# Modulated transformer layer: gated FFN, attention plus retention, gated FFN, final norm

A Trainium2 kernel in raw Bass, and a series of changes to it. Each change is traced through the code, then its result is given.

The kernel walks ten phases whose weight chunks the sync queue streams through a ring of four slots. The Scalar engine copies each chunk into `whi`, the Vector engine subtracts to get `wlo`, and the Tensor engine forms three products per tile into PSUM banks 0–3 for a body's first group and 4–7 for its second. In an UP body Scalar writes Silu of the first group into `s1`, Vector multiplies it by the second group into `s3`, and both split `s3` into the high and low halves of `hid`. After the IN phase, `heads`, `retention` and `attention` run the mixer on scratch buffers `s0` to `s3` and spare banks. Counted semaphores and each engine's own queue order the work; for some dependences between two Vector instructions the helper `then` raises and awaits `dve_step`.

## The inputs

The reference program's inputs, by name, type and shape:

~~~text
x: float32 [1, 256, 2048]
c: float32 [1, 2048]
w_ada: float32 [1, 2048, 18432]
b_ada: float32 [1, 18432]
g_ffn1: float32 [1, 2048]
w1_gate: float32 [1, 2048, 5632]
w1_up: float32 [1, 2048, 5632]
w1_down: float32 [1, 5632, 2048]
g_mix: float32 [1, 2048]
w_in: float32 [1, 2048, 6144]
w_out: float32 [1, 2048, 2048]
g_ffn2: float32 [1, 2048]
w2_gate: float32 [1, 2048, 5632]
w2_up: float32 [1, 2048, 5632]
w2_down: float32 [1, 5632, 2048]
g_final: float32 [2048]
~~~

## The kernel

This version passes the check below.

~~~python
from contextlib import ExitStack
import numpy as np
import concourse.bass as bass
import concourse.mybir as mybir
F32 = mybir.dt.float32
F32R = mybir.dt.float32r
ALU = mybir.AluOpType
ACT = mybir.ActivationFunctionType
AX = mybir.AxisListType
P = 128
T = 256
D = 2048
DT = D // P
FF = 5632
GW = 512
NT = GW // P
KC = 2
CH = KC * GW
RING = 4
SETS = 2
HEADS = 8
DH = 128
DK = 64
MIX_IN = 6144
EPS = 1e-6
ATT_SCALE = DH ** -0.5
RET_SCALE = DK ** -0.5
NEG = -1.0e30
FA = 6
FB = FF // GW - FA
ADA_CHUNKS = DT // KC
ADA_STEPS = DT
ACC = 8
AQ, AK, AV, RQ, RK, RV, RG = 0, 8, 16, 24, 28, 32, 40
NORM_PARTS = 4
class Phase:
    def __init__(self, kind, bodies, kt, ada, reduce, norm=None):
        self.kind, self.bodies, self.ada, self.reduce, self.norm = kind, bodies, ada, reduce, norm
        self.group_chunks = kt // KC
        self.chunks = 2 * self.group_chunks
UP, DOWN, IN, OUT = "up", "down", "in", "out"
PHASES = [
    Phase(UP, FA, DT, 1, True, norm=0), Phase(DOWN, 2, FA * NT, 1, False),
    Phase(UP, FB, DT, 1, True), Phase(DOWN, 2, FB * NT, 2, True),
    Phase(IN, MIX_IN // GW // 2, DT, 1, True, norm=1), Phase(OUT, 2, DT, 2, True),
    Phase(UP, FA, DT, 0, False, norm=2), Phase(DOWN, 2, FA * NT, 0, False),
    Phase(UP, FB, DT, 0, False), Phase(DOWN, 2, FB * NT, 0, False),
]
MIX = 4
ADA_FIRST = 2 * D // GW
ADA_MIX = 1
def plan():
    rows, c, g, a, h, r = [], 0, 0, ADA_FIRST, 0, 0
    for i, p in enumerate(PHASES):
        rows.append((c, g, a, h, r))
        c += p.chunks * p.bodies
        g += 2 * p.bodies
        a += p.ada * p.bodies + (ADA_MIX if i == MIX else 0)
        h += p.bodies if p.kind == UP else 0
        r += 2 * p.bodies if p.kind in (DOWN, OUT) else 0
    rows.append((c, g, a, h, r))
    return [list(x) for x in zip(*rows)]
CHUNK0, GROUP0, ADA0, HID0, RES0 = plan()
NORM_AT = [i for i, p in enumerate(PHASES) if p.norm is not None] + [len(PHASES)]
REDUCED = [ADA_FIRST]
for _i, _p in enumerate(PHASES):
    REDUCED.append(ADA0[_i + 1] if _p.reduce else REDUCED[-1])
assert ADA0[-1] == 9 * D // GW and all(p.chunks % RING == 0 for p in PHASES)
assert all(ADA0[i + 1] - REDUCED[i] <= ACC for i in range(len(PHASES)))
def reductions(i):
    return 1 + sum(p.reduce for p in PHASES[:i + 1])
TABLE = [("ident", P), ("ones_mean", P), ("ones_col", 2), ("rotate", P), ("cos", T), ("sin", T),
         ("mask", 3 * P), ("count", 3 * P), ("decay", HEADS * T)]
def tables():
    i = np.arange(P)
    part = {"ident": np.eye(P), "ones_mean": np.full((P, P), 1.0 / D), "ones_col": np.ones((P, 2))}
    rotate = np.zeros((P, P))
    rotate[i[1::2], i[0::2]] = -1.0
    rotate[i[0::2], i[1::2]] = 1.0
    part["rotate"] = rotate
    angle = np.repeat(np.float32(1.0) / (np.float32(10000.0) ** np.linspace(0, 1, DK // 2, dtype=np.float32)), 2)
    theta = (angle[i % DK][:, None] * np.arange(T, dtype=np.float32)[None, :]).astype(np.float64)
    part["cos"], part["sin"] = np.cos(theta), np.sin(theta)
    dist = np.concatenate([i[:, None] - i[None, :], i[:, None] + P - i[None, :], i[:, None] - i[None, :]], 1)
    count = sum(((dist >= 0) & (dist <= window) & (dist % dilation == 0)).astype(float)
                for window, dilation in ((128, 1), (512, 4), (2048, 16)))
    part["mask"], part["count"] = np.where(count > 0, 0.0, NEG), count
    far = np.arange(T)[None, :] - i[:, None]
    log_g = np.log(1.0 - 2.0 ** (-5.0 - np.arange(HEADS)))
    part["decay"] = np.concatenate(
        [np.where(far >= 0, np.exp(np.maximum(far, 0) * lg) * RET_SCALE, 0.0) for lg in log_g], 1)
    return np.concatenate([part[n] for n, _ in TABLE], 1).astype(np.float32)
def build(nc, x_in_t, c_in_t, w_ada, b_ada_t, gains_t, w_all, table_t, out_t):
    with ExitStack() as ctx:
        def sb(name, shape, dt=F32):
            return ctx.enter_context(nc.sbuf_tensor(name, shape, dt))
        def sem(name):
            return ctx.enter_context(nc.semaphore(name))
        xs = sb("residual", [P, DT, T])
        xsp = sb("x_split", [P, DT, 2 * T], F32R)
        raw = sb("w_raw", [P, RING, CH])
        whi = sb("w_hi", [P, RING, CH], F32R)
        wlo = sb("w_lo", [P, RING, CH], F32R)
        araw = sb("ada_raw", [P, RING, CH])
        acc = sb("ada_acc", [P, ACC, GW])
        s0 = sb("scratch0", [P, NT, T])
        s1 = sb("scratch1", [P, NT, T])
        s2 = sb("scratch2", [P, NT, T])
        s3 = sb("scratch3", [P, NT, T])
        tab = sb("table", [P, table_t.shape[1]])
        ada = sb("ada", [P, 9 * DT])
        gain = sb("gains", [P, 4, DT])
        scl = sb("mod_scale", [P, DT])
        gate = sb("res_gate", [P, DT])
        cc = sb("cond", [P, 2, DT])
        credit = sb("credit", [P, 7])
        rms = s1[:, 2, :]
        var = s1[:, 3, 0:6 * HEADS].rearrange("p (a n) -> p a n", a=3)
        mv = s1[:, 3, 64:64 + 4 * HEADS].rearrange("p (n a) -> p n a", a=2)
        stats = s1[:, 3, 128:140].rearrange("p (n a) -> p n a", n=2)
        mx = sb("score_max", [P, 2, 2])
        nmx = sb("neg_max", [P, 2, 2])
        den = sb("den", [P, 2, 2])
        rden = sb("rden", [P, 2, 2])
        HID_BYTES = FA * NT * 2 * T * 4
        assert HID_BYTES == (MIX_IN // P) * T * 4
        top = (nc.sbuf_usable_end - HID_BYTES) // 32 * 32
        assert nc.sbuf_base <= top, (nc.sbuf_base, top)
        hid = nc.alloc_sbuf_tensor_at("hidden", [P, FA * NT, 2 * T], F32R, offset=top)
        proj = nc.alloc_sbuf_tensor_at("projections", [P, MIX_IN // P, T], F32, offset=top)
        ps = ctx.enter_context(nc.psum_tensor("banks", [P, 8, 512], F32))
        tb, at = {}, 0
        for name, n in TABLE:
            tb[name] = tab[:, at:at + n]
            at += n
        ident, ones_mean, ones_col, rotate = tb["ident"], tb["ones_mean"], tb["ones_col"], tb["rotate"]
        cos, sin, mask, count = tb["cos"], tb["sin"], tb["mask"], tb["count"]
        const_in = sem("const_in")
        x_loaded = sem("x_loaded")
        raw_in = [sem(f"raw_in{i}") for i in range(RING)]
        ada_in = [sem(f"ada_in{i}") for i in range(RING)]
        hi_ready = sem("hi_ready")
        lo_ready = sem("lo_ready")
        w_free = sem("w_free")
        ada_step = sem("ada_step")
        in_kept = sem("in_kept")
        silu_ready = sem("silu_ready")
        hid_f32 = sem("hid_f32")
        hid_hi = sem("hid_hi")
        hid_ready = sem("hid_ready")
        res_step = sem("res_step")
        c_ready = sem("c_ready")
        ada_sum = sem("ada_sum")
        ada_out = sem("ada_out")
        sq_ready = sem("sq_ready")
        part_ready = sem("part_ready")
        mean_ready = sem("mean_ready")
        inv_ready = sem("inv_ready")
        rms_ready = sem("rms_ready")
        scl_ready = sem("scl_ready")
        xn_ready = sem("xn_ready")
        mod_f32 = sem("mod_f32")
        mod_hi = sem("mod_hi")
        mod_ready = sem("mod_ready")
        dve_step = sem("dve_step")
        act_step = sem("act_step")
        v_turned = sem("v_turned")
        v_kept = sem("v_kept")
        g_silu = sem("g_silu")
        rot_done = sem("rot_done")
        rot_kept = sem("rot_kept")
        ra_done = sem("ra_done")
        ra_kept = sem("ra_kept")
        ro_done = sem("ro_done")
        ro_kept = sem("ro_kept")
        var_ready = sem("var_ready")
        std_ready = sem("std_ready")
        ro_norm = sem("ro_norm")
        rt_done = sem("rt_done")
        y_f32 = sem("y_f32")
        y_hi = sem("y_hi")
        y_ready = sem("y_ready")
        sc_done = sem("sc_done")
        sc_masked = sem("sc_masked")
        max_ready = sem("max_ready")
        exp_ready = sem("exp_ready")
        p_ready = sem("p_ready")
        pt_done = sem("pt_done")
        pt_kept = sem("pt_kept")
        ao_done = sem("ao_done")
        out_ready = sem("out_ready")
        out_stored = sem("out_stored")
        block = ctx.enter_context(nc.Block())
        def ahead_range(i, peeled):
            return range(PHASES[i].chunks - (RING if peeled else 0))
        def ahead(i, it, j):
            p = PHASES[i]
            return (it * p.chunks + (CHUNK0[i] + RING + j),
                    it * (p.chunks // RING) + (CHUNK0[i] + RING + j) // RING)
        def group_end(i, it, g):
            p = PHASES[i]
            return it * p.chunks + (RING + CHUNK0[i] + (g + 1) * p.group_chunks)
        def spread(total, j, n):
            return range(total * j // n, total * (j + 1) // n)
        def att_buf(s, h):
            flat = s[:, :, :].rearrange("p a t -> p (a t)")
            return flat[:, (h % 2) * 512:(h % 2) * 512 + 3 * P]
        def run_phases(eng, body, after):
            for i, p in enumerate(PHASES):
                last = i == len(PHASES) - 1
                with eng.Fori(0, p.bodies - 1 if last else p.bodies) as it:
                    body(i, p, it, False)
                if last:
                    body(i, p, p.bodies - 1, True)
                after(i, p)
        @block.sync
        def _(sp):
            def ada_chunk(group, k):
                sp.wait_ge(ada_step, group * ADA_STEPS + 2 * (k + 1))
                sp.dma_start(araw[:, k % RING, :], w_ada[bass.ds(group * ADA_CHUNKS + k, 1), :, :]
                             .rearrange("a p n -> (a p) n")).then_inc(ada_in[k % RING], 16)
            def w_chunk(number, slot):
                sp.wait_ge(lo_ready, number + 1)
                sp.dma_start(raw[:, slot, :], w_all[bass.ds(number, 1), :, :]
                             .rearrange("a p n -> (a p) n")).then_inc(raw_in[slot], 16)
            sp.dma_start(xs[:, :, :], x_in_t).then_inc(x_loaded, 16)
            sp.dma_start(cc[:, 0, :], c_in_t).then_inc(const_in, 16)
            sp.dma_start(ada[:, :], b_ada_t).then_inc(const_in, 16)
            sp.dma_start(gain[:, :, :], gains_t).then_inc(const_in, 16)
            sp.dma_start(tab[:, :], table_t).then_inc(const_in, 16)
            with sp.Fori(0, ADA_FIRST) as g:
                for k in range(ADA_CHUNKS):
                    ada_chunk(g, k)
            for q in range(RING):
                w_chunk(q, q)
            def body(i, p, it, peeled):
                for j in ahead_range(i, peeled):
                    w_chunk(ahead(i, it, j)[0], j % RING)
                    for s in spread(p.ada * ADA_CHUNKS, j, p.chunks):
                        ada_chunk(it * p.ada + (ADA0[i] + s // ADA_CHUNKS), s % ADA_CHUNKS)
            def after(i, p):
                if i == MIX:
                    for k in range(ADA_CHUNKS):
                        ada_chunk(ADA0[i + 1] - ADA_MIX, k)
            run_phases(sp, body, after)
            for q in range(4):
                sp.wait_ge(out_ready, q + 1)
                sp.dma_start(out_t[:, 4 * q:4 * q + 4, :], xs[:, 4 * q:4 * q + 4, :]).then_inc(out_stored, 16)
            sp.wait_ge(out_stored, 64)
        @block.scalar
        def _(act):
            def w_hi(number, uses, slot):
                act.wait_ge(raw_in[slot], uses * 16 + 16)
                act.wait_ge(w_free, number + 1)
                nc.scalar.copy(whi[:, slot, :], raw[:, slot, :]).then_inc(hi_ready, 1)
            def squares(n):
                if n == 0:
                    act.wait_ge(x_loaded, 16)
                else:
                    act.wait_ge(res_step, SETS + RES0[NORM_AT[n]])
                for q in range(NORM_PARTS):
                    nc.scalar.activation(proj[:, 4 * q:4 * q + 4, :], xs[:, 4 * q:4 * q + 4, :],
                                         ACT.Square).then_inc(sq_ready, 1)
            def root(n):
                act.wait_ge(inv_ready, n + 1)
                nc.scalar.activation(rms, s1[:, 1, :], ACT.Sqrt).then_inc(rms_ready, 1)
            def modulate(n):
                act.wait_ge(scl_ready, n + 1)
                for j in range(DT // 2):
                    act.wait_ge(xn_ready, 8 * n + j + 1)
                    if j >= 2:
                        act.wait_ge(mod_ready, 8 * n + j - 1)
                    h = 2 * (j % 2)
                    for t in range(2):
                        k = 2 * j + t
                        ins = nc.scalar.activation(s3[:, h + t, :], s2[:, h + t, :], ACT.Identity,
                                                   bias=ada[:, 3 * n * DT + k:3 * n * DT + k + 1],
                                                   scale=scl[:, k:k + 1])
                    ins.then_inc(mod_f32, 1)
                    act.wait_ge(mod_f32, 8 * n + j + 1)
                    nc.scalar.copy(xsp[:, 2 * j:2 * j + 2, 0:T], s3[:, h:h + 2, :]).then_inc(mod_hi, 1)
            def heads():
                def keep_v(m):
                    act.wait_ge(v_turned, m + 1)
                    nc.scalar.copy(proj[:, (RV + m) if m < 8 else (AV + m - 8), :],
                                   ps[:, m % 2, 0:T]).then_inc(v_kept, 1)
                for m in range(8):
                    keep_v(m)
                act.wait_ge(in_kept, SETS + 2 * PHASES[MIX].bodies)
                nc.scalar.activation(proj[:, RG:RG + 8, :], proj[:, RG:RG + 8, :], ACT.Silu).then_inc(g_silu, 1)
                for m in range(8, 16):
                    keep_v(m)
                for h in range(HEADS):
                    act.wait_ge(ro_done, h + 1)
                    nc.scalar.copy(proj[:, RV + h, :], ps[:, 6 + h % 2, 0:T]).then_inc(ro_kept, 1)
                act.wait_ge(var_ready, 1)
                nc.scalar.activation(var[:, 2, :], var[:, 1, :], ACT.Sqrt).then_inc(std_ready, 1)
                for h in range(HEADS):
                    act.wait_ge(y_f32, h + 1)
                    nc.scalar.copy(xsp[:, HEADS + h, 0:T], s3[:, h % 2, :]).then_inc(y_hi, 1)
                for s in range(HEADS + 2):
                    if s < HEADS:
                        act.wait_ge(max_ready, s + 1)
                        e = att_buf(s0, s)
                        nc.scalar.activation(e[:, 0:P], e[:, 0:P], ACT.Exp, bias=nmx[:, s % 2, 0:1])
                        nc.scalar.activation(e[:, P:3 * P], e[:, P:3 * P], ACT.Exp,
                                             bias=nmx[:, s % 2, 1:2]).then_inc(exp_ready, 1)
                    if 1 <= s <= HEADS:
                        h = s - 1
                        act.wait_ge(pt_done, h + 1)
                        if h >= 2:
                            act.wait_ge(ao_done, h - 1)
                        nc.scalar.copy(att_buf(s1, h), ps[:, 4 + h % 2, 0:3 * P]).then_inc(pt_kept, 1)
                    if s >= 2:
                        h = s - 2
                        act.wait_ge(ao_done, h + 1)
                        nc.scalar.copy(xsp[:, h, 0:T], ps[:, 6 + h % 2, 0:T]).then_inc(y_hi, 1)
            act.wait_ge(const_in, 64)
            nc.scalar.activation(cc[:, 1, :], cc[:, 0, :], ACT.Silu).then_inc(c_ready, 1)
            squares(0)
            root(0)
            for q in range(RING):
                w_hi(q, 0, q)
            modulate(0)
            def body(i, p, it, peeled):
                for j in ahead_range(i, peeled):
                    if p.kind == UP and j == p.group_chunks:
                        act.wait_ge(w_free, group_end(i, it, 0))
                        nc.scalar.activation(s1[:, :, :], ps[:, 0:NT, 0:T], ACT.Silu).then_inc(silu_ready, 1)
                    number, uses = ahead(i, it, j)
                    w_hi(number, uses, j % RING)
                if p.kind == UP:
                    act.wait_ge(hid_f32, it + (HID0[i] + 2))
                    nc.scalar.copy(hid[:, bass.ds(it * NT, NT), 0:T], s3[:, :, :]).then_inc(hid_hi, 1)
            def after(i, p):
                if i == MIX:
                    heads()
                if i + 1 < len(PHASES) and PHASES[i + 1].norm is not None:
                    n = PHASES[i + 1].norm
                    squares(n)
                    root(n)
                    modulate(n)
            run_phases(act, body, after)
            squares(3)
            root(3)
        @block.vector
        def _(dve):
            steps = [0]
            def then(ins):
                steps[0] += 1
                ins.then_inc(dve_step, 1)
                dve.wait_ge(dve_step, steps[0])
            def w_lo(number, slot):
                dve.wait_ge(hi_ready, number + 1)
                nc.vector.tensor_tensor(wlo[:, slot, :], raw[:, slot, :], whi[:, slot, :].bitcast(F32),
                                        ALU.subtract).then_inc(lo_ready, 1)
            def ada_mac(group, k, slot):
                chunk = k // KC
                src = araw[:, chunk % RING, (k % KC) * GW:(k % KC) * GW + GW]
                dst = acc[:, bass.ds(slot, 1), :].rearrange("p a n -> p (a n)")
                if k % KC == 0:
                    dve.wait_ge(ada_in[chunk % RING],
                                group * (16 * ADA_CHUNKS // RING) + (chunk // RING + 1) * 16)
                if k == 0:
                    nc.vector.tensor_scalar(dst, src, cc[:, 1, 0:1], None, ALU.mult).then_inc(ada_step, 1)
                else:
                    dve.wait_ge(ada_step, group * ADA_STEPS + (2 * RING + k))
                    nc.vector.scalar_tensor_tensor(out=dst, in0=src, scalar=cc[:, 1, k:k + 1], in1=dst,
                                                   op0=ALU.mult, op1=ALU.add).then_inc(ada_step, 1)
            def ada_keep(rnd, first, n):
                dve.wait_ge(ada_sum, rnd)
                c = slice(first * NT, (first + n) * NT)
                nc.vector.tensor_tensor(ada[:, c], ps[:, 1, 0:n * NT], ada[:, c], ALU.add).then_inc(ada_out, 1)
                dve.wait_ge(ada_out, rnd)
            def set_gate(layer, factor):
                c = slice((3 * layer + 2) * DT, (3 * layer + 3) * DT)
                then(nc.vector.tensor_scalar(gate[:, :], ada[:, c], factor, None, ALU.mult))
            def mean_squares(n):
                for q in range(NORM_PARTS):
                    dve.wait_ge(sq_ready, NORM_PARTS * n + q + 1)
                    nc.vector.tensor_reduce(s0[:, q, :], proj[:, 4 * q:4 * q + 4, :].rearrange("p a t -> p t a"),
                                            AX.X, ALU.add).then_inc(part_ready, 1)
                dve.wait_ge(mean_ready, n + 1)
                then(nc.vector.tensor_scalar(s1[:, 0, :], ps[:, 0, 0:T], EPS, None, ALU.add))
                nc.vector.reciprocal(s1[:, 1, :], s1[:, 0, :]).then_inc(inv_ready, 1)
            def modulate(n):
                c = slice((3 * n + 1) * DT, (3 * n + 2) * DT)
                nc.vector.scalar_tensor_tensor(out=scl[:, :], in0=ada[:, c], scalar=1.0, in1=gain[:, n, :],
                                               op0=ALU.add, op1=ALU.mult).then_inc(scl_ready, 1)
                dve.wait_ge(rms_ready, n + 1)
                def lo(j):
                    dve.wait_ge(mod_hi, 8 * n + j + 1)
                    h = 2 * (j % 2)
                    nc.vector.tensor_tensor(xsp[:, 2 * j:2 * j + 2, T:2 * T], s3[:, h:h + 2, :],
                                            xsp[:, 2 * j:2 * j + 2, 0:T].bitcast(F32),
                                            ALU.subtract).then_inc(mod_ready, 1)
                for j in range(DT // 2):
                    if j >= 2:
                        dve.wait_ge(mod_f32, 8 * n + j - 1)
                    h = 2 * (j % 2)
                    for t in range(2):
                        ins = nc.vector.tensor_tensor(s2[:, h + t, :], xs[:, 2 * j + t, :], rms, ALU.mult)
                    ins.then_inc(xn_ready, 1)
                    if j >= 1:
                        lo(j - 1)
                lo(DT // 2 - 1)
            def take_group(i, p, it, g):
                if p.kind == UP and g == 0:
                    return
                dve.wait_ge(w_free, group_end(i, it, g))
                r = ps[:, NT * g:NT * g + NT, 0:T]
                if p.kind == UP:
                    dve.wait_ge(silu_ready, it + (HID0[i] + 2))
                    nc.vector.tensor_tensor(s3[:, :, :], s1[:, :, :], r, ALU.mult).then_inc(hid_f32, 1)
                elif p.kind == IN:
                    nc.vector.tensor_copy(proj[:, bass.ds(it * 2 * NT + g * NT, NT), :], r).then_inc(in_kept, 1)
                else:
                    for n in range(NT):
                        tile = it * 2 * NT + (g * NT + n)
                        x = xs[:, bass.ds(tile, 1), :].rearrange("p a t -> p (a t)")
                        ins = nc.vector.scalar_tensor_tensor(out=x, in0=r[:, n, :], scalar=gate[:, bass.ds(tile, 1)],
                                                             in1=x, op0=ALU.mult, op1=ALU.add)
                    ins.then_inc(res_step, 1)
            def hid_lo(i, it):
                dve.wait_ge(hid_hi, it + (HID0[i] + 1))
                tiles = bass.ds(it * NT, NT)
                nc.vector.tensor_tensor(hid[:, tiles, T:2 * T], s3[:, :, :], hid[:, tiles, 0:T].bitcast(F32),
                                        ALU.subtract).then_inc(hid_ready, 1)
            def retention():
                for j in range(4):
                    dve.wait_ge(rot_done, j + 1)
                    if j >= 1:
                        dve.wait_ge(rot_kept, j)
                    for t in range(2):
                        x = proj[:, RQ + 2 * j + t, :]
                        nc.vector.tensor_tensor(s0[:, t, :], x, cos, ALU.mult)
                        ins = nc.vector.tensor_tensor(s1[:, t, :], ps[:, 2 + j % 2, t * T:t * T + T], sin, ALU.mult)
                    then(ins)
                    nc.vector.tensor_tensor(proj[:, RQ + 2 * j:RQ + 2 * j + 2, :], s0[:, 0:2, :], s1[:, 0:2, :],
                                            ALU.add).then_inc(rot_kept, 1)
                for s in range(HEADS + 1):
                    if s < HEADS:
                        dve.wait_ge(ra_done, s + 1)
                        if s >= 2:
                            dve.wait_ge(ro_done, s - 1)
                        a, bank = att_buf(s2, s), 4 + s % 2
                        dec = tb["decay"][:, s * T:s * T + T]
                        nc.vector.tensor_tensor(a[:, 0:T], ps[:, bank, 0:T], dec, ALU.mult)
                        nc.vector.tensor_tensor(a[:, T:T + P], ps[:, bank, T:T + P], dec[:, 0:P],
                                                ALU.mult).then_inc(ra_kept, 1)
                    if s >= 1:
                        h = s - 1
                        dve.wait_ge(ro_kept, h + 1)
                        nc.vector.bn_stats(stats[:, 0, :], proj[:, RV + h, 0:P])
                        then(nc.vector.bn_stats(stats[:, 1, :], proj[:, RV + h, P:T]))
                        nc.vector.bn_aggr(mv[:, 2 * h, :], stats[:, 0, :])
                        then(nc.vector.bn_aggr(mv[:, 2 * h + 1, :], stats[:, 1, :]))
                then(nc.vector.tensor_scalar(var[:, 0, :], mv[:, :, 1], EPS, None, ALU.add))
                nc.vector.reciprocal(var[:, 1, :], var[:, 0, :]).then_inc(var_ready, 1)
                dve.wait_ge(std_ready, 1)
                def norm(h):
                    for t in range(2):
                        o = proj[:, RV + h, t * P:t * P + P]
                        ins = nc.vector.tensor_scalar(o, o, mv[:, 2 * h + t, 0:1], var[:, 2, 2 * h + t:2 * h + t + 1],
                                                      ALU.subtract, ALU.mult)
                    ins.then_inc(ro_norm, 1)
                norm(0)
                dve.wait_ge(g_silu, 1)
                for s in range(HEADS + 1):
                    if s + 1 < HEADS:
                        norm(s + 1)
                    if s < HEADS:
                        dve.wait_ge(rt_done, s + 1)
                        if s >= 2:
                            dve.wait_ge(y_ready, s - 1)
                        nc.vector.tensor_tensor(s3[:, s % 2, :], ps[:, 2 + s % 2, 0:T], proj[:, RG + s, :],
                                                ALU.mult).then_inc(y_f32, 1)
                    if s >= 1:
                        h = s - 1
                        dve.wait_ge(y_hi, h + 1)
                        nc.vector.tensor_tensor(xsp[:, HEADS + h, T:2 * T], s3[:, h % 2, :],
                                                xsp[:, HEADS + h, 0:T].bitcast(F32), ALU.subtract).then_inc(y_ready, 1)
            def attention():
                for s in range(HEADS + 3):
                    if s < HEADS:
                        dve.wait_ge(sc_done, s + 1)
                        if s >= 2:
                            dve.wait_ge(pt_done, s - 1)
                        e = att_buf(s0, s)
                        nc.vector.scalar_tensor_tensor(out=e, in0=ps[:, s % 2, 0:3 * P], scalar=ATT_SCALE, in1=mask,
                                                       op0=ALU.mult, op1=ALU.add).then_inc(sc_masked, 1)
                        dve.wait_ge(sc_masked, s + 1)
                        nc.vector.tensor_reduce(mx[:, s % 2, 0:1], e[:, 0:P], AX.X, ALU.max)
                        then(nc.vector.tensor_reduce(mx[:, s % 2, 1:2], e[:, P:3 * P], AX.X, ALU.max))
                        nc.vector.tensor_scalar(nmx[:, s % 2, :], mx[:, s % 2, :], -1.0, None,
                                                ALU.mult).then_inc(max_ready, 1)
                        for k in range(2 * s, 2 * s + 2):
                            ada_mac(ADA0[MIX + 1] - ADA_MIX, k, ADA0[MIX + 1] - ADA_MIX - REDUCED[MIX])
                    if 1 <= s <= HEADS:
                        h = s - 1
                        dve.wait_ge(exp_ready, h + 1)
                        e = att_buf(s0, h)
                        for b, cut in enumerate((slice(0, P), slice(P, 3 * P))):
                            ins = nc.vector.tensor_tensor_reduce(e[:, cut], e[:, cut], count[:, cut], 1.0, 0.0, ALU.mult,
                                                                 ALU.add, den[:, h % 2, b:b + 1])
                        then(ins)
                        then(nc.vector.reciprocal(rden[:, h % 2, :], den[:, h % 2, :]))
                        for b, cut in enumerate((slice(0, P), slice(P, 3 * P))):
                            ins = nc.vector.tensor_scalar(e[:, cut], e[:, cut], rden[:, h % 2, b:b + 1], None, ALU.mult)
                        ins.then_inc(p_ready, 1)
                    if s >= 3:
                        h = s - 3
                        dve.wait_ge(y_hi, HEADS + h + 1)
                        nc.vector.tensor_tensor(xsp[:, h, T:2 * T], ps[:, 6 + h % 2, 0:T],
                                                xsp[:, h, 0:T].bitcast(F32), ALU.subtract).then_inc(y_ready, 1)
            nc.vector.memset(credit[:, 0:1], 0.0).then_inc(lo_ready, RING)
            nc.vector.memset(credit[:, 1:2], 0.0).then_inc(w_free, RING)
            nc.vector.memset(credit[:, 2:3], 0.0).then_inc(ada_step, 2 * RING)
            nc.vector.memset(credit[:, 3:4], 0.0).then_inc(in_kept, SETS)
            nc.vector.memset(credit[:, 4:5], 0.0).then_inc(res_step, SETS)
            nc.vector.memset(credit[:, 5:6], 0.0).then_inc(silu_ready, 1)
            nc.vector.memset(credit[:, 6:7], 0.0).then_inc(hid_f32, 1)
            mean_squares(0)
            dve.wait_ge(c_ready, 1)
            with dve.Fori(0, ADA_FIRST) as g:
                for k in range(ADA_STEPS):
                    ada_mac(g, k, g)
            ada_keep(1, 0, ADA_FIRST)
            for q in range(RING):
                w_lo(q, q)
            modulate(0)
            def body(i, p, it, peeled):
                for j in ahead_range(i, peeled):
                    if j == p.group_chunks:
                        take_group(i, p, it, 0)
                    w_lo(ahead(i, it, j)[0], j % RING)
                    for s in spread(p.ada * ADA_STEPS, j, p.chunks):
                        ada_mac(it * p.ada + (ADA0[i] + s // ADA_STEPS), s % ADA_STEPS,
                                it * p.ada + (ADA0[i] - REDUCED[i] + s // ADA_STEPS))
                take_group(i, p, it, 1)
                if p.kind == UP:
                    hid_lo(i, it)
            def after(i, p):
                if i == MIX:
                    retention()
                    attention()
                if p.reduce:
                    ada_keep(reductions(i), REDUCED[i], REDUCED[i + 1] - REDUCED[i])
                if i == 0:
                    set_gate(0, 0.5)
                if i == MIX:
                    set_gate(1, 1.0)
                if i == MIX + 1:
                    set_gate(2, 0.5)
                if i + 1 < len(PHASES) and PHASES[i + 1].norm is not None:
                    mean_squares(PHASES[i + 1].norm)
                    modulate(PHASES[i + 1].norm)
            run_phases(dve, body, after)
            mean_squares(3)
            dve.wait_ge(rms_ready, 4)
            for k in range(DT):
                ins = nc.vector.scalar_tensor_tensor(out=xs[:, k, :], in0=xs[:, k, :], scalar=gain[:, 3, k:k + 1],
                                                     in1=rms, op0=ALU.mult, op1=ALU.mult)
                if k % 4 == 3:
                    ins.then_inc(out_ready, 1)
        @block.tensor
        def _(pe):
            def group_chunk(slot, x, k0, bank, last_k):
                for k in range(k0, k0 + KC):
                    for n in range(NT):
                        at = (k - k0) * GW + n * P
                        o, hi, lo = ps[:, bank + n, 0:T], whi[:, slot, at:at + P], wlo[:, slot, at:at + P]
                        nc.tensor.matmul(o, hi, x[:, k, 0:T], start=(k == 0), stop=False)
                        nc.tensor.matmul(o, hi, x[:, k, T:2 * T], start=False, stop=False)
                        ins = nc.tensor.matmul(o, lo, x[:, k, 0:T], start=False, stop=(k == last_k))
                return ins
            def ada_sums(total, n):
                pe.wait_ge(ada_step, 2 * RING + total * ADA_STEPS)
                for m in range(n):
                    for t in range(NT):
                        ins = nc.tensor.matmul(ps[:, 1, m * NT + t:m * NT + t + 1], acc[:, m, t * P:t * P + P],
                                               ones_col[:, 0:1], start=True, stop=True)
                ins.then_inc(ada_sum, 1)
            def mean(n):
                for q in range(NORM_PARTS):
                    pe.wait_ge(part_ready, NORM_PARTS * n + q + 1)
                    ins = nc.tensor.matmul(ps[:, 0, 0:T], ones_mean, s0[:, q, :], start=(q == 0),
                                           stop=(q == NORM_PARTS - 1))
                ins.then_inc(mean_ready, 1)
            def heads():
                pe.wait_ge(in_kept, SETS + 2 * PHASES[MIX].bodies)
                for j in range(4):
                    if j >= 2:
                        pe.wait_ge(rot_kept, j - 1)
                    x = proj[:, RQ + 2 * j:RQ + 2 * j + 2, :].rearrange("p a t -> p (a t)")
                    nc.tensor.matmul(ps[:, 2 + j % 2, :], rotate, x, start=True, stop=True).then_inc(rot_done, 1)
                for m in range(16):
                    v = proj[:, (RV + m) if m < 8 else (AV + m - 8), :]
                    if m >= 2:
                        pe.wait_ge(v_kept, m - 1)
                    for t in range(2):
                        ins = nc.tensor.transpose(ps[:, m % 2, t * P:t * P + P], v[:, t * P:t * P + P], ident)
                    ins.then_inc(v_turned, 1)
                pe.wait_ge(rot_kept, 4)
                for s in range(HEADS + 1):
                    if s < HEADS:
                        if s >= 2:
                            pe.wait_ge(ra_kept, s - 1)
                        rows = slice(DK * (s % 2), DK * (s % 2) + DK)
                        q, k = proj[rows, RQ + s // 2, :], proj[rows, RK + s // 2, :]
                        bank = 4 + s % 2
                        nc.tensor.matmul(ps[:, bank, 0:T], k[:, 0:P], q, start=True, stop=True)
                        nc.tensor.matmul(ps[:, bank, T:T + P], k[:, P:T], q[:, P:T], start=True,
                                         stop=True).then_inc(ra_done, 1)
                    if s >= 1:
                        h = s - 1
                        pe.wait_ge(ra_kept, h + 1)
                        pe.wait_ge(v_kept, h + 1)
                        if h >= 2:
                            pe.wait_ge(ro_kept, h - 1)
                        a, v, bank = att_buf(s2, h), proj[:, RV + h, :], 6 + h % 2
                        nc.tensor.matmul(ps[:, bank, 0:P], a[:, 0:P], v[:, 0:P], start=True, stop=True)
                        nc.tensor.matmul(ps[:, bank, P:T], a[:, P:T], v[:, 0:P], start=True, stop=False)
                        nc.tensor.matmul(ps[:, bank, P:T], a[:, T:T + P], v[:, P:T], start=False,
                                         stop=True).then_inc(ro_done, 1)
                for h in range(HEADS):
                    pe.wait_ge(ro_norm, h + 1)
                    if h >= 2:
                        pe.wait_ge(y_f32, h - 1)
                    for t in range(2):
                        ins = nc.tensor.transpose(ps[:, 2 + h % 2, t * P:t * P + P], proj[:, RV + h, t * P:t * P + P],
                                                  ident)
                    ins.then_inc(rt_done, 1)
                pe.wait_ge(v_kept, 16)
                pe.wait_ge(ra_kept, HEADS)
                pe.wait_ge(ro_kept, HEADS)
                for s in range(HEADS + 2):
                    if s < HEADS:
                        if s >= 2:
                            pe.wait_ge(sc_masked, s - 1)
                        q, k = proj[:, AQ + s, :], proj[:, AK + s, :]
                        nc.tensor.matmul(ps[:, s % 2, 0:P], q[:, 0:P], k[:, 0:P], start=True, stop=True)
                        nc.tensor.matmul(ps[:, s % 2, P:3 * P], q[:, P:T], k, start=True,
                                         stop=True).then_inc(sc_done, 1)
                    if 1 <= s <= HEADS:
                        h = s - 1
                        pe.wait_ge(p_ready, h + 1)
                        if h >= 2:
                            pe.wait_ge(pt_kept, h - 1)
                        e = att_buf(s0, h)
                        for b in range(3):
                            ins = nc.tensor.transpose(ps[:, 4 + h % 2, b * P:b * P + P], e[:, b * P:b * P + P], ident)
                        ins.then_inc(pt_done, 1)
                    if s >= 2:
                        h = s - 2
                        pe.wait_ge(pt_kept, h + 1)
                        if h >= 2:
                            pe.wait_ge(y_ready, HEADS + h - 1)
                        pt, v, bank = att_buf(s1, h), proj[:, AV + h, :], 6 + h % 2
                        nc.tensor.matmul(ps[:, bank, 0:T], v[:, 0:P], pt[:, 0:T], start=True, stop=False,
                                         skip_group_check=True)
                        nc.tensor.matmul(ps[:, bank, P:T], v[:, P:T], pt[:, T:T + P], start=False, stop=True,
                                         skip_group_check=True).then_inc(ao_done, 1)
                pe.wait_ge(y_ready, 2 * HEADS)
            pe.wait_ge(const_in, 64)
            mean(0)
            ada_sums(ADA_FIRST, ADA_FIRST)
            def set_out(i, bodies, g):
                if PHASES[i].kind == UP:
                    pe.wait_ge(hid_f32 if g else silu_ready, bodies + (HID0[i] + 1))
                elif PHASES[i].kind == IN:
                    pe.wait_ge(in_kept, bodies * 2 + (SETS - 1 + g))
                else:
                    pe.wait_ge(res_step, bodies * 2 + (SETS - 1 + g + RES0[i]))
            def body(i, p, it):
                x = hid if p.kind == DOWN else xsp
                for g in range(2):
                    if i > 0:
                        set_out(i - 1, PHASES[i - 1].bodies, g)
                    set_out(i, it, g)
                    for j in range(p.group_chunks):
                        c = g * p.group_chunks + j
                        pe.wait_ge(lo_ready, it * p.chunks + (RING + CHUNK0[i] + c + 1))
                        if p.norm is not None and g == 0:
                            pe.wait_ge(mod_ready, 8 * p.norm + j + 1)
                        if p.kind == DOWN and g == 0 and j in (0, p.group_chunks - 2):
                            pe.wait_ge(hid_ready, HID0[i] - (j == 0))
                        group_chunk(c % RING, x, KC * j, NT * g, KC * p.group_chunks - 1).then_inc(w_free, 1)
            for i, p in enumerate(PHASES):
                with pe.Fori(0, p.bodies) as it:
                    body(i, p, it)
                if i == MIX:
                    heads()
                if p.reduce or (i + 1 < len(PHASES) and PHASES[i + 1].norm is not None) or i == len(PHASES) - 1:
                    for g in range(SETS):
                        set_out(i, p.bodies, g)
                if p.reduce:
                    ada_sums(REDUCED[i + 1], REDUCED[i + 1] - REDUCED[i])
                    pe.wait_ge(ada_out, reductions(i))
                if i + 1 < len(PHASES) and PHASES[i + 1].norm is not None:
                    mean(PHASES[i + 1].norm)
            mean(3)
def chunks(w):
    k, n = w.shape
    return w.reshape(k // (KC * P), KC, P, n // GW, GW).transpose(3, 0, 2, 1, 4).reshape(n // GW, k // (KC * P), P, CH)
def columns(v):
    return np.ascontiguousarray(v.reshape(-1, P).T)
def weights_in_order(w1_gate, w1_up, w1_down, w_in, w_out, w2_gate, w2_up, w2_down):
    total = sum(p.chunks * p.bodies for p in PHASES)
    flat = np.empty((total, P, CH), np.float32)
    at = 0
    def put(part):
        nonlocal at
        part = part.reshape(-1, P, CH)
        flat[at:at + len(part)] = part
        at += len(part)
    def swiglu(gate, up, down):
        gate, up, down = chunks(gate), chunks(up), chunks(down)
        cut = FA * NT // KC
        for first, last in ((0, FA), (FA, FA + FB)):
            for g in range(first, last):
                put(gate[g])
                put(up[g])
            put(down[:, :cut] if first == 0 else down[:, cut:])
    swiglu(w1_gate, w1_up, w1_down)
    put(chunks(w_in))
    put(chunks(w_out))
    swiglu(w2_gate, w2_up, w2_down)
    return flat
def kernel(x, c, w_ada, b_ada, g_ffn1, w1_gate, w1_up, w1_down, g_mix, w_in, w_out,
           g_ffn2, w2_gate, w2_up, w2_down, g_final):
    import concourse.bacc as _bacc
    from concourse.bass_utils import run_bass_kernel_spmd as _run
    nc = _bacc.Bacc("TRN2", target_bir_lowering=False, num_devices=1)
    arrays = {
        "x_t": np.ascontiguousarray(x[0].T.reshape(DT, P, T).transpose(1, 0, 2)),
        "c_t": columns(c[0]),
        "w_ada_chunks": chunks(w_ada[0]).reshape(-1, P, CH),
        "b_ada_t": columns(b_ada[0]),
        "gains_t": np.stack([columns(g_ffn1[0]), columns(g_mix[0]), columns(g_ffn2[0]), columns(g_final)], 1),
        "w_chunks": weights_in_order(w1_gate[0], w1_up[0], w1_down[0], w_in[0], w_out[0], w2_gate[0], w2_up[0],
                                     w2_down[0]),
        "tables": tables(),
    }
    args = [nc.dram_tensor(name, a.shape, F32, kind="ExternalInput").ap() for name, a in arrays.items()]
    out = nc.dram_tensor("out_t", (P, DT, T), F32, kind="ExternalOutput").ap()
    build(nc, *args, out)
    r = _run(nc, [arrays], core_ids=[0])
    got = r.results[0]["out_t"]
    return np.ascontiguousarray(got.transpose(1, 0, 2).reshape(D, T).T)[None]
~~~

## The check

Each version is built for the chip and then run in the instruction-level simulator with its race detector on. The run must end, and the outputs must be finite and agree with the reference within bounds. A version can fail by a data race (a PSUM bank conflict among them), a semaphore race, a deadlock, NaN or inf, wrong values, a read of memory that it has not written, or a refusal by the build. The simulator fills memory that was never written with NaN and refuses most reads of bytes that still belong to an earlier tile.

## Change 1, to the kernel above

~~~diff
--- before.py
+++ after.py
@@ -454,7 +454,8 @@
                         nc.vector.bn_stats(stats[:, 0, :], proj[:, RV + h, 0:P])
                         then(nc.vector.bn_stats(stats[:, 1, :], proj[:, RV + h, P:T]))
                         nc.vector.bn_aggr(mv[:, 2 * h, :], stats[:, 0, :])
-                        then(nc.vector.bn_aggr(mv[:, 2 * h + 1, :], stats[:, 1, :]))
+                        ins = nc.vector.bn_aggr(mv[:, 2 * h + 1, :], stats[:, 1, :])
+                then(ins)
                 then(nc.vector.tensor_scalar(var[:, 0, :], mv[:, :, 1], EPS, None, ALU.add))
                 nc.vector.reciprocal(var[:, 1, :], var[:, 0, :]).then_inc(var_ready, 1)
                 dve.wait_ge(std_ready, 1)
~~~

The change takes the wait after the second `bn_aggr` out of the per-head loop in `retention` and places one such wait after the loop. Two things are to be checked: whether each `bn_aggr` has read its half of `stats` before the next head's `bn_stats` overwrites it, and whether the single `then(ins)` covers every write to `mv` that the following `tensor_scalar` reads.

`stats` is one pair of six-value halves in `s1[:, 3, 128:140]`, used again by every head. For head 0 the two `bn_stats` fill it, the `then` on the second one waits, and the two `bn_aggr` read it. No wait on either `bn_aggr` now follows inside the loop. Head 1's `bn_stats(stats[:, 0, :], ...)` comes in iteration s = 2, behind waits for `ra_done` 3, `ro_done` 1 and `ro_kept` 2. `ro_kept` 2 leads back through `ro_done` 2 to `ra_kept` 2, which Vector raised in iteration s = 1 ahead of head 0's `bn_stats`. The other two rest on `ra_kept` 1. None reports that head 0's first `bn_aggr` has read its half.

After the loop `ins` is head 7's second `bn_aggr`. It is the last of 16 writes to disjoint pairs of `mv` in a FIFO queue, so `then(ins)` covers the `tensor_scalar`.

The race is therefore on `stats[:, 0, :]`. The Trainium skill's page "VectorE: DVE Perf Modes" measures stale data for a same-engine read after a write and reports none for such a write after a read, but the race detector wants that order shown too.

Verdict: it fails with a data race.

Result: the version failed with a data race.

~~~text
RaceCondition: Single-core race (core 0)
WRITE(scratch1) without proper synchronization with prior op READ(scratch1) which is DVE instruction #1027, but this WRITE is only synchronized with DVE instructions through #1026.
Prior Instruction I-5468 : DVE BNStatsAggregate wait:S[dve_step]>=8 out=[dt.float32@scratch1_set+832:[[1024, 128], [1, 2]]] in=[dt.float32@scratch1_set+896:[[1024, 128], [1, 6]]] 
Current Instruction I-5475 : DVE BNStats wait:S[ro_kept]>=2 out=[dt.float32@scratch1_set+896:[[1024, 128], [1, 6]]] in=[dt.float32@projections_50_set+8448:[[12288, 128], [1, 128]]] 
~~~

## Change 2, to the kernel above

~~~diff
--- before.py
+++ after.py
@@ -330,7 +330,7 @@
                     number, uses = ahead(i, it, j)
                     w_hi(number, uses, j % RING)
                 if p.kind == UP:
-                    act.wait_ge(hid_f32, it + (HID0[i] + 2))
+                    act.wait_ge(hid_f32, it + (HID0[i] + 1))
                     nc.scalar.copy(hid[:, bass.ds(it * NT, NT), 0:T], s3[:, :, :]).then_inc(hid_hi, 1)
             def after(i, p):
                 if i == MIX:
@@ -410,7 +410,7 @@
                 dve.wait_ge(w_free, group_end(i, it, g))
                 r = ps[:, NT * g:NT * g + NT, 0:T]
                 if p.kind == UP:
-                    dve.wait_ge(silu_ready, it + (HID0[i] + 2))
+                    dve.wait_ge(silu_ready, it + (HID0[i] + 1))
                     nc.vector.tensor_tensor(s3[:, :, :], s1[:, :, :], r, ALU.mult).then_inc(hid_f32, 1)
                 elif p.kind == IN:
                     nc.vector.tensor_copy(proj[:, bass.ds(it * 2 * NT + g * NT, NT), :], r).then_inc(in_kept, 1)
@@ -518,8 +518,6 @@
             nc.vector.memset(credit[:, 2:3], 0.0).then_inc(ada_step, 2 * RING)
             nc.vector.memset(credit[:, 3:4], 0.0).then_inc(in_kept, SETS)
             nc.vector.memset(credit[:, 4:5], 0.0).then_inc(res_step, SETS)
-            nc.vector.memset(credit[:, 5:6], 0.0).then_inc(silu_ready, 1)
-            nc.vector.memset(credit[:, 6:7], 0.0).then_inc(hid_f32, 1)
             mean_squares(0)
             dve.wait_ge(c_ready, 1)
             with dve.Fori(0, ADA_FIRST) as g:
@@ -667,7 +665,7 @@
             ada_sums(ADA_FIRST, ADA_FIRST)
             def set_out(i, bodies, g):
                 if PHASES[i].kind == UP:
-                    pe.wait_ge(hid_f32 if g else silu_ready, bodies + (HID0[i] + 1))
+                    pe.wait_ge(hid_f32 if g else silu_ready, bodies + HID0[i])
                 elif PHASES[i].kind == IN:
                     pe.wait_ge(in_kept, bodies * 2 + (SETS - 1 + g))
                 else:
~~~

The change removes the two memsets that credit `silu_ready` and `hid_f32` and lowers by one the counts awaited on them in `body`, `take_group` and `set_out`. Two things are to be checked: whether every wait on either semaphore still stands for the same real increment as before, and whether the waits in `set_out` for the first UP body build and are met at a count of zero.

`silu_ready` is raised once per UP body by Scalar's Silu, and `hid_f32` once per UP body by Vector's multiply in `take_group`. The memsets added one to each. Scalar's wait in `body` asked for the credit plus `it` + `HID0[i]` + 1 multiplies and now asks for those multiplies alone. `take_group` changes in the same way for Silu. `set_out` asked for 1 + `bodies` + `HID0[i]` and now asks for `bodies + HID0[i]`, all earlier bodies in both forms. No other line waits on the two semaphores.

In phase 0 `HID0[0]` is 0, so the count is the loop value plus 0. The same form already builds as the accumulator index `it * p.ada + (ADA0[i] - REDUCED[i] + s // ADA_STEPS)`. At `it` = 0 a semaphore holding 0 meets it. Calls with a fixed count ask for at least 6.

The first weight matmuls still cannot overwrite banks 0 and 1 early. They wait for `lo_ready` 5, raised by `w_lo(0, 0)`, which Vector issues after its awaited reads of bank 0 in `mean_squares(0)` and bank 1 in `ada_keep`.

Verdict: it passes the check.

Result: the version passed the check.

## Change 3, to the kernel above

~~~diff
--- before.py
+++ after.py
@@ -410,7 +410,7 @@
                 dve.wait_ge(w_free, group_end(i, it, g))
                 r = ps[:, NT * g:NT * g + NT, 0:T]
                 if p.kind == UP:
-                    dve.wait_ge(silu_ready, it + (HID0[i] + 2))
+                    dve.wait_ge(silu_ready, it + (HID0[i] + 1))
                     nc.vector.tensor_tensor(s3[:, :, :], s1[:, :, :], r, ALU.mult).then_inc(hid_f32, 1)
                 elif p.kind == IN:
                     nc.vector.tensor_copy(proj[:, bass.ds(it * 2 * NT + g * NT, NT), :], r).then_inc(in_kept, 1)
~~~

The change lowers by one the `silu_ready` count that `take_group` awaits before it multiplies `s1` into `s3`, and keeps the credit memset. Two things are to be checked: whether this body's Silu write of `s1` is ordered before that multiply, by `silu_ready` or through `hi_ready`, `lo_ready` and `w_free`, and whether the next Silu overwrites `s1` only after the multiply has read it.

In an UP body Scalar reaches `j == p.group_chunks`, which is 8, writes Silu into `s1`, and then performs `w_hi` for j = 8 to 15. Only the copies in `w_hi` raise `hi_ready`. In the first body 4 + 8 = 12 of them precede the Silu, so a count of 13 or more comes from a copy behind it. Vector runs `w_lo` for j = 15 before `take_group(i, p, it, 1)`, and that `w_lo` waits for `hi_ready` 20. The Trainium skill's page "PSUM — Partial Sum Buffer" states that the ScalarE queue is strict FIFO and that an increment attached to an engine instruction fires on its completion. The Silu is therefore ordered before the multiply through `hi_ready`, although the credit and earlier bodies alone now meet the `silu_ready` wait. Each later body adds its own number of chunks to both sides.

At the body's end Scalar still waits for `hid_f32` at `it + (HID0[i] + 2)`: the credit, the multiplies of all earlier UP bodies and this body's multiply. The next body's Silu stands behind that wait in the same queue, so it overwrites `s1` only after the multiply has read it.

Verdict: it passes the check.

Result: the version passed the check.
